# A change to a kernel

A Trainium2 kernel in raw Bass. Each change is traced through the code before it is run; then its result is given, and at the end why.

## The inputs

From the reference program:

~~~python
D_MODEL = 1024
BATCH = 1
SEQ = 256
DEPTH = 1
N_MIXERS = 4
CHUNK = 64
CONV_K = 5
PLE_DIM = 256
GDN_QK_HEADS = 8
GDN_V_HEADS = 16
GDN_HEAD_DIM = 128
GDN_KEY_WIDTH = GDN_QK_HEADS * GDN_HEAD_DIM
GDN_VAL_WIDTH = GDN_V_HEADS * GDN_HEAD_DIM
GDN_CONV_CH = 2 * GDN_KEY_WIDTH + GDN_VAL_WIDTH
GDN_IN = GDN_CONV_CH + GDN_VAL_WIDTH + 4 * GDN_V_HEADS
M2_D_INNER = 2 * D_MODEL
M2_HEAD_DIM = 64
M2_HEADS = M2_D_INNER // M2_HEAD_DIM
M2_GROUPS = 4
M2_HEADS_PER_GROUP = M2_HEADS // M2_GROUPS
M2_STATE = 128
M2_CONV_CH = M2_D_INNER + 2 * M2_GROUPS * M2_STATE
M2_IN = M2_D_INNER + M2_CONV_CH + 2 * M2_HEADS
HG_EXPAND = 128
HG_HEADS = D_MODEL // HG_EXPAND
HG_WIDTH = HG_HEADS * HG_EXPAND
HG_IN = 5 * HG_WIDTH
GLA_HEADS = 4
GLA_KEY_WIDTH = D_MODEL // 2
GLA_VAL_WIDTH = D_MODEL
GLA_K = GLA_KEY_WIDTH // GLA_HEADS
GLA_V = GLA_VAL_WIDTH // GLA_HEADS
GLA_GATE_RANK = 16
GLA_GATE_TEMP = 16.0
GLA_IN = 2 * GLA_KEY_WIDTH + 2 * GLA_VAL_WIDTH + 2 * GLA_GATE_RANK
def setup_inputs(seed=0):
    out = dict(first_inputs(seed))
    for name, value in second_inputs(seed + 1).items():
        if name != "x":
            out[name + "_2"] = value
    return out
def setup_inputs(seed=0):
    import zlib
    import numpy as np
    out = dict(_drawn_inputs(seed))
    spreads = {}
    factors = {'gdn_norm_w': 2.805,
     'moe_b_group': 8.0,
     'moe_b_router': 4.663,
     'e_norm_2': 2.729,
     'e_g_head_2': 4.725,
     'e_s_pool_2': 5.519,
     'o_norm_2': 3.845,
     'o_g_kv_2': 8.0,
     'o_g_q_2': 8.0,
     'o_g_k_2': 8.0}
    for name, (base, spread) in spreads.items():
        noise = np.random.default_rng([zlib.crc32(name.encode()), seed]).standard_normal(out[name].shape)
        drawn = base * np.exp(spread * noise) if base else spread * noise
        out[name] = jnp.asarray(drawn.astype(out[name].dtype))
    for name, factor in factors.items():
        out[name] = (out[name] * factor).astype(out[name].dtype)
    return out
~~~

## The kernel

This version passes the check below. Parts that the changes do not touch are left out, as marked.

~~~python
import numpy as np
import concourse.bass as bass
from concourse import mybir
F32 = mybir.dt.float32
ALU = mybir.AluOpType
ACT = mybir.ActivationFunctionType
AX, AXY = mybir.AxisListType.X, mybir.AxisListType.XY
P = 128
T = 256
NT = T // P
D = 1024
KT = D // P
UC = 256
QKH, VH, HD = 8, 16, 128
REP = VH // QKH
TAPS = 5
EXPERTS, TOPK, HID, GROUPS = 32, 2, 256, 4
EPG = EXPERTS // GROUPS
AH, AD = 4, 256
# ... lines 20 to 23 left out
GRP = 4
# ... lines 25 to 28 left out
RING = (15, 14, 13, 12, 11, 10, 4, 5, 9, 8, 7, 6, 16, 17, 0, 1, 2, 3, 18, 19, 20, 21, 22, 23)
# ... lines 30 to 34 left out
NSLOT = 24
# ... lines 36 to 38 left out
ARENA = 27500
U_GDN = 0
U_GOUT = U_GDN + 3 * QKH
U_MOE = U_GOUT + 8
U_PE = U_MOE + 3 * EXPERTS
U_POOL = U_PE + 5
U_EIN = U_POOL + 1
U_EOUT = U_EIN + 27
U_OIN = U_EOUT + 8
U_OOUT = U_OIN + 8
# ... lines 49 to 54 stand in the diff
    def __init__(self, sem, base, step):
        self.sem, self.base, self.step, self.n = sem, base, step, 0
    def up(self):
        self.n += self.step
        return self.sem, self.step
    def __call__(self, n):
        assert n > 0
        return self.sem, self.base + n * self.step
    def last(self):
        assert self.base + self.n > 0
        return self.sem, self.base + self.n
class Signals:
    def __init__(self, nc):
        self.nc, self.idle, self.lent = nc, {}, []
    def of(self, engine, name, step=1):
        spare = self.idle.setdefault((engine, step), [])
        sem, base = spare.pop(0) if spare else (self.nc.alloc_semaphore(name), 0)
        signal = Signal(sem, base, step)
        self.lent.append(((engine, step), signal))
        return signal
    def stage_done(self):
        for key, signal in self.lent:
            self.idle[key].append((signal.sem, signal.base + signal.n))
# ... lines 78 to 80 left out
def constants():
# ... lines 82 to 118 left out
    flat = lambda g: {k: np.ascontiguousarray(v.reshape(P, -1).astype(np.float32)) for k, v in g.items()}
    return {"common": flat(common), "delta": flat(delta), "late": flat(late), "pool": flat({"window": window})}
def const_map(group):
    at, out = 0, {}
# ... lines 123 to 126 left out
class Build:
    def __init__(self, nc, ins, out):
        self.nc, self.ins, self.out = nc, ins, out
        self.signals = Signals(nc)
        self.multiplied = [Signal(nc.alloc_semaphore(f"slot{s}_multiplied"), 0, 1) for s in range(NSLOT)]
        self.arrived = [Signal(nc.alloc_semaphore(f"slot{s}_arrived"), 0, 16) for s in range(NSLOT)]
        self.stored = Signal(nc.alloc_semaphore("output_stored"), 0, 16)
        self.ps = nc.alloc_psum_tensor("ps", [P, 8, 512], F32)
        self.slots = nc.alloc_sbuf_tensor("slots", [P, 6, KT, UC], F32)
# ... lines 136 to 164 left out
    def bank(self, b, n=512, at=0):
        return self.ps[:, b, at:at + n]
# ... lines 167 to 172 left out
    def slot(self, s):
# ... lines 174 to 181 left out
        at = 0 if s == 18 else ARENA - (16 - s) * KT * UC
# ... lines 183 to 186 left out
    def flat(self, s):
        return self.slot(s).rearrange("p a b -> p (a b)")
    def fill(self, slot, unit):
# ... lines 190 to 192 left out
        SP.dma_start(self.slot(slot), self.ins["wu"][unit]).then_inc(*self.arrived[slot].up())
    def project(self, lhs, units, halves, emptied=None, slots=(0, 1, 2, 3), base=0):
        M, groups, done = self.nc.tensor, 4 // halves, []
        for i in range(units // halves):
# ... lines 197 to 199 left out
            for h in range(halves):
                s = slots[(i * halves + h) % len(slots)]
                M.wait_ge(*self.arrived[s](self.multiplied[s].n + 1))
# ... lines 203 to 210 left out
    def turn_tensor(self, src, ktiles, banks, turned, kept):
        M = self.nc.tensor
        n = len(banks)
        for j in range(ktiles // 2):
            if j >= n:
                M.wait_ge(*kept(j - n + 1))
# ... lines 217 to 221 left out
    def turn_scalar(self, dst, ktiles, banks, turned, kept, scale=None):
        A, n = self.nc.scalar, len(banks)
        for j in range(ktiles // 2):
# ... lines 225 to 231 left out
            q.then_inc(*kept.up())
    def gdn(self):
# ... lines 234 to 247 left out
        g.S, g.R, g.U = (al(n, [P, 2, REP, P]) for n in ("S", "R", "U"))
# ... lines 249 to 253 left out
        two_w, dm_at, rows = eight(), eight(), eight()
        g.W[0], g.W[2] = whole(two_w[:, 0:1024]), whole(two_w[:, 1024:2048])
        assert late % 3 == 1
        g.dm, g.at = whole(dm_at[:, 0:1024]), whole(dm_at[:, 1024:2048])
# ... lines 258 to 271 left out
        g.raw = al("raw", [P, 4, T + TAPS - 1])
# ... lines 273 to 320 left out
    def gdn_sync(self, g):
        SP, I = self.nc.sync, self.ins
# ... lines 323 to 325 left out
        first = I["wu"][U_GDN]
        SP.dma_start(self.slots[:, 0, 0:KT // 2, :], first[:, 0:KT // 2, :]).then_inc(*g.first_in.up())
        SP.dma_start(self.slots[:, 0, KT // 2:KT, :], first[:, KT // 2:KT, :]).then_inc(*self.arrived[0].up())
        SP.dma_start(self.cst[:, :], I["c_common"]).then_inc(*g.cst_in.up())
        for dst, name in ((g.alog, "gdn_a_log"), (g.dtb, "gdn_dt_bias")):
            SP.dma_start(dst[:, :], I[name].rearrange("a d h -> a (d h)").to_broadcast([P, 32])).then_inc(
# ... lines 332 to 378 left out
    def gdn_tensor(self, g):
        M, c, bank, ps = self.nc.tensor, self.c, self.bank, self.ps
# ... lines 381 to 384 left out
        def project_half(h, j, part):
# ... lines 386 to 389 left out
            if part == 1 and (h, j) == (0, 0):
                M.wait_ge(*self.arrived[s](1))
            if part == 0:
                if (h, j) != (0, 0):
                    M.wait_ge(*self.arrived[s](self.multiplied[s].n + 1))
# ... lines 395 to 604 left out
        for part in range(2):
# ... lines 606 to 609 left out
        for h in range(QKH):
            step, ahead, next_half = h > 0, h + 1 < QKH, h + 2 < QKH
# ... lines 612 to 683 left out
        for part in (2, 3):
# ... lines 685 to 695 left out
        M, s, t = self.nc.tensor, OUT_SLOTS[0][cg], part // 2
# ... lines 697 to 708 left out
        M, s = self.nc.tensor, OUT_SLOTS[1][cg]
# ... lines 710 to 718 left out
    def gdn_scalar(self, g):
        A, bank, two, col, ps, hx = self.nc.scalar, self.bank, self.two, self.col, self.ps, g.halves
# ... lines 721 to 907 left out
        for h in range(QKH):
            step, ahead, next_half = h > 0, h + 1 < QKH, h + 2 < QKH
# ... lines 910 to 975 left out
    def gdn_vector(self, g):
        V, bank, ps, hx, c = self.nc.vector, self.bank, self.ps, g.halves, self.c
        flat = lambda a: a.rearrange("p a b i -> p (a b i)")
# ... lines 979 to 982 left out
        def bars(h):
# ... lines 984 to 988 left out
            rows = g.rowsb[h % 2].rearrange("p (a n) -> p a n", a=2) if h else ps[:, 5:7, :]
            V.tensor_tensor(by_cc(g.dm), rows, wide("bars"), ALU.subtract).then_inc(*g.barred.up())
        def conv(h, pair, tap):
            kept, done = ((g.qk_kept, g.qk_conv), (g.vr_kept, g.v_conv))[pair]
# ... lines 993 to 1133 left out
        for h in range(QKH):
            step, ahead = h > 0, h + 1 < QKH
# ... lines 1136 to 1179 left out
    def gdn_gpsimd(self, g):
        G = self.nc.gpsimd
        by_cc = lambda a: a.rearrange("p a b i -> p a (b i)")
        def copy_x(h):
# ... lines 1184 to 1186 left out
            for n, p in enumerate(g.quarters):
                d, at = n // 2, 32 * (n % 2)
# ... lines 1189 to 1223 left out
    def moe(self):
# ... lines 1225 to 1227 left out
        g.rows = al("rows", [P, 2, D])
# ... lines 1229 to 1274 left out
        g.spill_in, g.spill_hidden, g.spill_turned, g.spill_downed, g.spill_over, g.spill_silu, g.spill_kept, \
            g.spill_made, g.spill_share, g.spill_x_turned, g.spill_x_kept = (
                Signal(self.nc.alloc_semaphore(n), 0, step) for n, step in (
# ... lines 1278 to 1321 left out
    def moe_sync(self, g):
        SP, I = self.nc.sync, self.ins
# ... lines 1324 to 1336 left out
        for rows in (slice(0, KT // 2), slice(KT // 2, KT)):
# ... lines 1338 to 1347 left out
    def moe_sync_rest(self, g):
        SP, I = self.nc.sync, self.ins
        last = range(3 * EXPERTS - GRP, 3 * EXPERTS)
        for u in range(NSLOT + 8, last[0]):
            self.fill(RING[u % NSLOT], U_MOE + u)
        for b in range(2):
            for u in last:
                s = RING[u % NSLOT]
                part = lambda a: a.rearrange("p (f n) -> p f n", f=2)[:, :, b * 512:(b + 1) * 512]
# ... lines 1357 to 1364 left out
        for at, name in ((0, "ln_g"), (1, "ln_b")):
# ... lines 1366 to 1368 left out
        M, bank, c = self.nc.tensor, self.bank, self.c
# ... lines 1370 to 1405 left out
        self.projected = [self.out_done(2), self.out_done(4)] + [
            self.multiplied[OUT_SLOTS[1][cg]].last() for cg in (1, 2, 3)]
# ... lines 1408 to 1424 left out
        M, bank = self.nc.tensor, self.bank
# ... lines 1426 to 1437 left out
    def hidden_tensor(self, g, i):
        M, bank, c, FT = self.nc.tensor, self.bank, self.c, HID // P
        for half in range(2):
            if half == 1 and i > 0:
                self.scatter(g, i - 1)
            slots = self.step_slots(i, half)
# ... lines 1444 to 1475 left out
    def step_slots(self, i, j):
        slots = [RING[(12 * i + 4 * j + e) % NSLOT] for e in range(GRP)]
# ... lines 1478 to 1480 left out
    def down(self, g, i):
        M, FT = self.nc.tensor, HID // P
        slots = self.step_slots(i, 2)
# ... lines 1484 to 1500 left out
        M = self.nc.tensor
# ... lines 1502 to 1508 left out
    def last_down(self, g):
        M, FT, n = self.nc.tensor, HID // P, STEPS - 1
        slots = [RING[(12 * n + 8 + e) % NSLOT] for e in range(GRP)]
        M.wait_ge(*g.low_in(GRP))
        M.wait_ge(*g.ht_kept(STEPS))
        for b in range(2):
            if b == 1:
                for s in slots:
                    M.wait_ge(*self.arrived[s](self.multiplied[s].n + 1))
            for f in range(FT):
                for e in range(GRP):
# ... lines 1520 to 1523 left out
                    if b == 1 and f == FT - 1:
                        q.then_inc(*self.multiplied[slots[e]].up())
# ... lines 1526 to 1536 left out
        A = self.nc.scalar
# ... lines 1538 to 1567 left out
    def hidden_scalar(self, g, i):
        A = self.nc.scalar
# ... lines 1570 to 1572 left out
        A.activation(g.sg[:, :], self.bank(2, HID), ACT.Silu).then_inc(*g.silu.up())
# ... lines 1574 to 1583 left out
        A = self.nc.scalar
# ... lines 1585 to 1589 left out
        M = self.nc.tensor
# ... lines 1591 to 1597 left out
        A, var = self.nc.scalar, g.stats[:, t, 25:26]
        n = 2 * row + t + 1
        A.wait_ge(*g.var(n))
        A.activation(var, var, ACT.Ln, bias=self.col(1)).then_inc(*g.var_ln.up())
        A.wait_ge(*g.var_ln(n))
        A.activation(var, var, ACT.Exp, scale=-0.5).then_inc(*g.var_exp.up())
    def norm_kept_scalar(self, g, row, t, bank):
        A = self.nc.scalar
# ... lines 1606 to 1612 left out
        V = self.nc.vector
# ... lines 1614 to 1619 left out
    def norm_centre(self, g, row, t):
        V, st, x = self.nc.vector, g.stats, self.x[:, t]
        V.wait_ge(*g.var_exp(2 * row + t + 1))
        V.tensor_scalar(x, x, st[:, t, 24:25], st[:, t, 25:26], ALU.subtract, ALU.mult).then_inc(*g.centred.up())
    def norm_rows(self, g, row, t):
        V, x, w, b = self.nc.vector, self.x[:, t], g.rows[:, 0], g.rows[:, 1]
# ... lines 1626 to 1633 left out
        V.tensor_tensor(x, x, w, ALU.mult).then_inc(*g.step.up())
        V.wait_ge(*g.step.last())
        V.tensor_tensor(x, x, b, ALU.add).then_inc(*g.normed.up())
    def moe_vector(self, g):
        V, c, bank, m = self.nc.vector, self.c, self.bank, g.m
        NG = GROUPS + EXPERTS
        def v(q):
            q.then_inc(*g.step.up())
            V.wait_ge(*g.step.last())
# ... lines 1643 to 1649 left out
        def add_out(n, t, at, width, b):
            V.wait_ge(*self.projected[n])
            x = self.x[:, t, at:at + width]
            V.scalar_tensor_tensor(x, x, ALPHA, bank(b, width), ALU.mult, ALU.add).then_inc(*g.x_added.up())
# ... lines 1654 to 1706 left out
        V.tensor_tensor(m[:, :, 4], g.best[:, :, 1], g.best[:, :, 0], ALU.subtract).then_inc(*g.top_gap.up())
        V.tensor_tensor(e2[:, :, :], e2[:, :, :], g.best[:, :, 0:1].to_broadcast([P, NT, EPG]), ALU.subtract).then_inc(
            *g.below_top.up())
        V.tensor_tensor(e1[:, :, 0:GROUPS], gl, m[:, :, 0].unsqueeze(2).to_broadcast([P, NT, GROUPS]),
                        ALU.subtract).then_inc(*g.shifted.up())
# ... lines 1712 to 1746 left out
        V, bank = self.nc.vector, self.bank
# ... lines 1748 to 1765 left out
        V = self.nc.vector
# ... lines 1767 to 1781 left out
        M, FT, bank = self.nc.tensor, HID // P, self.bank
# ... lines 1783 to 1815 left out
        A, FT = self.nc.scalar, HID // P
# ... lines 1817 to 1830 left out
        V = self.nc.vector
# ... lines 1832 to 1841 left out
    def moe_last_tensor(self, g):
        self.last_down(g)
        self.nc.tensor.wait_ge(*g.loaded(1))
        self.nc.tensor.wait_ge(*self.arrived[4](self.multiplied[4].n + 1))
# ... lines 1846 to 1861 left out
        A = self.nc.scalar
# ... lines 1863 to 1869 left out
    def moe_end_vector(self, g):
        V = self.nc.vector
        V.wait_ge(g.spill_over.sem, 1)
        st = g.stats
        def add(t, half):
            V.wait_ge(*g.half_scattered[half](t + 1))
            x = self.x[:, t, half * 512:(half + 1) * 512]
            V.scalar_tensor_tensor(x, x, ALPHA, self.bank(4 + 2 * t + half), ALU.mult, ALU.add).then_inc(*g.step.up())
            V.wait_ge(*g.step.last())
        def stats(t, half):
            V.bn_stats(st[:, t, 6 * half:6 * half + 6], self.x[:, t, half * 512:(half + 1) * 512]).then_inc(*g.step.up())
        def variance(t):
            V.wait_ge(*g.step.last())
# ... lines 1883 to 1904 left out
        self.raw_turned, self.raw_kept, self.squared = (
            new("PE", "raw_x_turned_again"), new("ACT", "raw_x_kept_again"), new("ACT", "x_squared"))
        self.xe = self.yt[:, 0:KT, :]
# ... lines 1908 to 1916 left out
    def embed_tensor(self, g):
        M, n2 = self.nc.tensor, self.norm2
        for t in range(NT):
            for cg, s in enumerate(GATE_SLOTS):
                if t == 0:
                    M.wait_ge(*self.arrived[s](self.multiplied[s].n + 1))
# ... lines 1923 to 1935 left out
        g.projected = [self.multiplied[s].last() for s in GATE_SLOTS]
        M.wait_ge(*self.arrived[0](self.multiplied[0].n + 1))
        for c in range(4):
            M.wait_ge(*self.raw_kept(c + 1))
# ... lines 1940 to 1948 left out
        M = self.nc.tensor
# ... lines 1950 to 1955 left out
    def embed_scalar(self, g):
        A = self.nc.scalar
        def gate(cg):
            A.wait_ge(*g.projected[cg])
            A.activation(g.sg[:, cg], self.bank(4 + cg).rearrange("p (t n) -> p t n", t=NT), ACT.Sigmoid).then_inc(
                *g.gates.up())
        def keep(c):
# ... lines 1963 to 1966 left out
            q.then_inc(*self.raw_kept.up())
# ... lines 1968 to 1984 left out
    def embed_vector(self, g):
        V = self.nc.vector
        for cg in range(4):
# ... lines 1988 to 1995 left out
            V.tensor_tensor(xc, xc, g.sg[:, cg], ALU.add).then_inc(*self.embedded.up())
    def even(self):
# ... lines 1998 to 2001 left out
        self.const_views("pool", self.slots[:, 4].rearrange("p a b -> p (a b)"))
        g.ecw, g.bif = al("ecw", [P, 16, 4]), al("bif", [P, 2 * AH])
# ... lines 2004 to 2006 left out
        self.wkc = self.beside(22, UC + IH)
        self.top = self.even_top
        g.qk, g.pj = al("qk", [P, 16, T]), al("pj", [P, 5, NT, D])
        g.raw, g.cws = al("raw", [P, 8, T + 3]), al("cws", [P, 8, 4])
        g.gt = al("gt", [P, NT, 2 * AH])
        g.diag, g.rrow = al("diag", [P, NT, P]), al("rrow", [P, T])
        g.lf, g.l2, g.bc, g.ai = (al(n, [P, NT, AH]) for n in ("lf", "l2", "bc", "ai"))
        g.ab, g.arow = al("ab", [P, NT, AH, P]), al("arow", [P, AH, T])
        g.ww = (al("w0", [P, AH, P]), al("w1", [P, AH, T]))
# ... lines 2016 to 2039 stand in the diff
        self.even_sync(g)
        self.even_tensor(g)
        self.even_scalar(g)
        self.even_vector(g)
    def even_sync(self, g):
        SP, I = self.nc.sync, self.ins
        SP.wait_ge(*self.embedded(4))
        n = const_map("pool")[1]
        SP.wait_ge(*self.multiplied[4](self.arrived[4].n // 16))
        SP.dma_start(self.slots[:, 4].rearrange("p a b -> p (a b)")[:, 0:n], I["c_pool"]).then_inc(
            *self.arrived[4].up())
        SP.dma_start(g.late_at, I["c_late"]).then_inc(*g.loaded.up())
        SP.dma_start(g.ecw[:, :, :], I["ecw"]).then_inc(*g.loaded.up())
        SP.dma_start(g.bif[:, :], I["e_b_if_2"].to_broadcast([P, 2 * AH])).then_inc(*g.loaded.up())
# ... lines 2054 to 2056 left out
        for s in (20, 21):
            SP.wait_ge(*self.multiplied[s].last())
# ... lines 2059 to 2065 left out
        for s in (22, 23):
            SP.wait_ge(*self.multiplied[s].last())
# ... lines 2068 to 2071 left out
    def even_tensor(self, g):
        M, c, bank = self.nc.tensor, self.c, self.bank
        g.qk_done = [self.first_unit]
        for i in range(2):
            for s in range(4):
# ... lines 2077 to 2085 left out
                M.wait_ge(*self.arrived[s](self.multiplied[s].n + 1))
# ... lines 2087 to 2099 left out
        q.then_inc(*g.values_gates.up())
        g.projected = [g.values_gates(1)] + self.project_on(g, 1, 1)
# ... lines 2102 to 2107 left out
        for n in (2, 3):
            g.projected += self.project_on(g, n, 1)
        M.wait_ge(*g.ab_made(1))
        for h in range(AH):
# ... lines 2112 to 2114 left out
        q.then_inc(*g.a_rows.up())
        M.wait_ge(*g.silu(2))
        M.wait_ge(*g.kept(1))
        for h in range(AH):
            for k in range(2):
                M.matmul(bank(4 + h // 2, T, (h % 2) * T), g.qk[:, 2 * h + k, P:2 * P], g.qk[:, 8 + 2 * h + k, :],
                         start=(k == 0), stop=(k == 1), skip_group_check=True)
        M.wait_ge(*g.rows_kept(2))
        for h in range(AH):
            for k in range(2):
# ... lines 2125 to 2140 stand in the diff
                    q = M.matmul(bank(4 + 2 * t + h // 2, AD, (h % 2) * AD), g.wt[:, h, t + s, :],
# ... lines 2142 to 2147 stand in the diff
        pw = self.slots[:, 5].rearrange("p a b -> p (a b)").rearrange("p (g f n) -> p g f n", g=4, f=2)
        def pool(i):
            b = i % 2
            if i >= 2:
                M.wait_ge(*g.p_kept(i - 1))
            reach = P + POOL_WINDOWS[i]
            for f in range(2):
                for s, (at, n) in enumerate(((0, reach), (P, P))):
                    q = M.matmul(bank(b, n, f * T + at), g.pj[:, 4, s, (2 * i + f) * P:(2 * i + f + 1) * P],
                                 win[:, i, s, at:at + n], start=(s == 0), stop=(s == NT - 1), skip_group_check=True)
            q.then_inc(*(self.multiplied[4] if i == 3 else g.pooled).up())
        def mix(i):
            b = i % 2
            M.wait_ge(*g.p_kept(i + 1))
            if i >= 2:
                M.wait_ge(*g.zb_made(i - 1))
# ... lines 2164 to 2167 left out
            q.then_inc(*(self.multiplied[5] if i == 3 else g.mixed).up())
        def turn_pooled(j):
            M.wait_ge(*g.zb_made(j + 1))
# ... lines 2171 to 2174 left out
            q.then_inc(*g.zb_turned.up())
# ... lines 2176 to 2182 left out
        M.wait_ge(*g.hn_made(2))
# ... lines 2184 to 2188 left out
        def out_half(cg, h, t):
            s = (2 * cg + h) % 4
            if t == 0:
                M.wait_ge(*self.arrived[s](self.multiplied[s].n + 1))
            for k in range(KT):
                if (cg, h, t) == (0, 1, 0) and k % 2 == 0:
                    if k == 4:
                        turn_pooled(3)
                    M.wait_ge(*g.zb_kept(k // 2 + 1))
# ... lines 2198 to 2207 left out
        M.wait_ge(*g.za_made(1))
        self.turn_tensor(g.pj[:, 1], KT, [4, 5, 6, 7], g.za_turned, g.za_kept)
        out_half(1, 1, 1)
        M.wait_ge(*g.za_kept(4))
# ... lines 2212 to 2216 left out
            out_half(cg, 1, 0)
            out_half(cg, 1, 1)
            self.turn_columns(cg - 1)
            out_half(cg, 0, 0)
            out_half(cg, 0, 1)
    def turn_columns(self, c):
        M = self.nc.tensor
        M.wait_ge(*self.even_added(c + 1))
        for j in range(2):
            for t in range(NT):
# ... lines 2227 to 2232 stand in the diff
            if n > 3:
                M.wait_ge(*g.kept(n + s - 3))
            M.wait_ge(*self.arrived[s](self.multiplied[s].n + 1))
            for t in range(NT):
                for k in range(KT):
                    q = M.matmul(self.bank(s, UC, t * UC), self.xe[:, k, t * P:(t + 1) * P],
                                 self.slots[:, s, k, :], start=(t == 0 and k == 0), stop=(k == KT - 1),
                                 skip_group_check=True)
            q.then_inc(*self.multiplied[s].up())
            done.append(self.multiplied[s].last())
        return done
    def even_scalar(self, g):
        A, bank = self.nc.scalar, self.bank
        r = self.rms[:, 8:8 + NT]
        A.wait_ge(*g.sums_made(1))
        A.activation(r, r, ACT.Ln, scale=1.0 / D, bias=self.col(0)).then_inc(*g.st_ln.up())
        A.wait_ge(*g.st_ln(1))
        A.activation(r, r, ACT.Exp, scale=-0.5).then_inc(*g.st_exp.up())
        A.wait_ge(*g.r_spread(1))
        A.activation(g.rrow[:, :], bank(5, T), ACT.Copy).then_inc(*g.rrow_kept.up())
        for i in range(2):
            A.wait_ge(*g.convolved(8 * i + 8))
            o = g.qk[:, 8 * i:8 * i + 8, :]
            A.activation(o, o, ACT.Silu).then_inc(*g.silu.up())
        A.wait_ge(*g.projected[0])
        for t in range(NT):
            q = A.activation(g.gt[:, t], bank(5 * t, 2 * AH, UC), ACT.Copy, scale=r[:, t:t + 1])
        q.then_inc(*g.gates_kept.up())
        for t in range(NT):
            q = A.activation(g.pj[:, 0, t, 0:UC], bank(5 * t, UC), ACT.Copy, scale=r[:, t:t + 1])
        q.then_inc(*g.kept.up())
        A.preload_act_table_set("natural_log_exp_and_others")
        A.wait_ge(*g.abs_made(1))
        A.activation(g.l2[:, :, :], g.l2[:, :, :], ACT.Exp, scale=-1.0).then_inc(*g.abs_exp.up())
        A.wait_ge(*g.abs_exp(1))
        A.activation(g.l2[:, :, :], g.l2[:, :, :], ACT.Ln, bias=1.0).then_inc(*g.soft_ln.up())
        for cg in range(1, 4):
            A.wait_ge(*g.projected[cg])
            for t in range(NT):
                q = A.activation(g.pj[:, 0, t, cg * UC:(cg + 1) * UC], bank(cg, UC, t * UC), ACT.Copy,
                                 scale=r[:, t:t + 1])
            q.then_inc(*g.kept.up())
        A.wait_ge(*g.a_rows(1))
# ... lines 2276 to 2302 stand in the diff
            A.wait_ge(*(g.pool_done if i == 3 else g.pooled(i + 1)))
            A.activation(g.pT[:, 2 * b:2 * b + 2], bank(b).rearrange("p (f t) -> p f t", f=2), ACT.Copy).then_inc(
                *g.p_kept.up())
        for t in range(NT):
            A.wait_ge(*g.hn_made(t + 1))
            A.wait_ge(*g.w_made(2))
            A.wait_ge(*g.w_turned(3))
            if t > 0:
                A.wait_ge(*g.h_sq(t))
            for h in range(AH):
                q = A.activation(g.ww[1][:, h], g.hn[:, t, h], ACT.Square, accum_out=g.mm[:, 5, t, h:h + 1])
            q.then_inc(*g.h_sq.up())
        self.turn_scalar(self.yt[:, 8:16], KT, [4, 5, 6, 7], g.zb_turned, g.zb_kept, g.fcol(F_POOL))
        A.wait_ge(*g.h_sq(2))
        A.activation(g.mm[:, 5], g.mm[:, 5], ACT.Ln, scale=1.0 / AD, bias=self.col(0)).then_inc(*g.h_ln.up())
        A.wait_ge(*g.h_ln(1))
        A.activation(g.mm[:, 5], g.mm[:, 5], ACT.Exp, scale=-0.5).then_inc(*g.h_exp.up())
        self.turn_scalar(self.yt[:, 0:8], KT, [4, 5, 6, 7], g.za_turned, g.za_kept, g.fcol(F_HEAD))
        for cg in range(4):
# ... lines 2322 to 2325 left out
            A.wait_ge(*self.even_added(cg + 1))
# ... lines 2327 to 2329 left out
    def even_vector(self, g):
        V, c, bank = self.nc.vector, self.c, self.bank
        def v(q):
            q.then_inc(*g.step.up())
            V.wait_ge(*g.step.last())
        r = self.rms[:, 8:8 + NT]
        V.memset(g.raw[:, :, 0:3], 0.0).then_inc(*g.raw_clear.up())
        V.wait_ge(*self.squared(2 * 4))
        V.tensor_reduce(r, self.rms[:, 0:8].rearrange("p (t c) -> p t c", t=NT), AX, ALU.add).then_inc(
# ... lines 2339 to 2347 left out
        for i in range(2):
            if i > 0:
                V.wait_ge(*g.convolved(8))
            v(V.tensor_copy(g.cws[:, :, :], g.ecw[:, 8 * i:8 * i + 8, :]))
            for s in range(4):
                V.wait_ge(*g.qk_done[4 * i + s])
                if i > 0:
                    V.wait_ge(*g.convolved(2 * s + 2))
                V.tensor_tensor(g.raw[:, 2 * s:2 * s + 2, 3:3 + T], bank(s).rearrange("p (n t) -> p n t", n=2),
                                g.rrow[:, :].unsqueeze(1).to_broadcast([P, 2, T]), ALU.mult).then_inc(*g.raw_made.up())
                V.wait_ge(*g.raw_made(4 * i + s + 1))
                for tap in range(4):
                    for n in range(2):
                        j = 2 * s + n
                        o, src = g.qk[:, 8 * i + j, :], g.raw[:, j, tap:tap + T]
                        if tap == 0:
                            V.tensor_scalar(o, src, g.cws[:, j, 0:1], None, ALU.mult).then_inc(*g.tap.up())
                        else:
                            V.wait_ge(*g.tap(24 * i + 6 * s + 2 * (tap - 1) + n + 1))
                            V.scalar_tensor_tensor(o, src, g.cws[:, j, tap:tap + 1], o, ALU.mult, ALU.add).then_inc(
                                *(g.convolved if tap == 3 else g.tap).up())
        V.wait_ge(*g.gates_kept(1))
        v(V.tensor_tensor(g.gt[:, :, :], g.gt[:, :, :], g.bif[:, :].unsqueeze(1).to_broadcast([P, NT, 2 * AH]), ALU.add))
# ... lines 2371 to 2381 stand in the diff
            S, w = (t + 1) * P, g.ww[t]
            v(V.tensor_tensor(w[:, :, :], g.arow[:, :, 0:S], g.late[:, t, 0:S].unsqueeze(1).to_broadcast([P, AH, S]),
                              ALU.subtract))
            v(V.tensor_reduce(mm[:, 0, t], w[:, :, :], AX, ALU.max))
# ... lines 2386 to 2391 stand in the diff
                src = bank(4 + h // 2, T, (h % 2) * T) if t == 1 else bank(6, P, h * P)
                q = V.scalar_tensor_tensor(w[:, h], src, AD ** -0.5, w[:, h], ALU.mult, ALU.mult,
                                           accum_out=mm[:, 2, t, h:h + 1])
            v(q)
# ... lines 2396 to 2403 stand in the diff
            for h in range(AH):
                q = V.scalar_tensor_tensor(g.hn[:, t, h], bank(4 + 2 * t + h // 2, AD, (h % 2) * AD),
                                           mm[:, 4, t, h:h + 1], og[:, h], ALU.mult, ALU.mult)
            q.then_inc(*g.hn_made.up())
        for i in range(4):
            V.wait_ge(*(g.mix_done if i == 3 else g.mixed(i + 1)))
            cols = g.pj[:, 2, :, i * UC:(i + 1) * UC]
            V.tensor_tensor(cols, cols, bank(2 + i % 2).rearrange("p (t n) -> p t n", t=NT), ALU.mult).then_inc(
                *g.zb_made.up())
        V.wait_ge(*g.h_exp(1))
        for t in range(NT):
            za = g.pj[:, 1, t].rearrange("p (h d) -> p h d", h=AH)
            for h in range(AH):
                q = V.scalar_tensor_tensor(za[:, h], g.hn[:, t, h], mm[:, 5, t, h:h + 1], za[:, h],
                                           ALU.mult, ALU.mult)
        q.then_inc(*g.za_made.up())
        for i in range(4):
            V.wait_ge(*g.out_done[i])
            cols = self.x[:, :, i * UC:(i + 1) * UC]
            V.tensor_tensor(cols, cols, bank(i).rearrange("p (t n) -> p t n", t=NT), ALU.add).then_inc(
# ... lines 2424 to 2486 left out
    def odd_sync(self, g):
        SP, I = self.nc.sync, self.ins
# ... lines 2489 to 2499 left out
    def odd_tensor(self, g):
        M, c, bank = self.nc.tensor, self.c, self.bank
        M.wait_ge(*self.arrived[5](self.multiplied[5].n + 1))
# ... lines 2503 to 2539 left out
        def queries(i):
            M.wait_ge(*self.arrived[i](self.multiplied[i].n + 1))
# ... lines 2542 to 2565 left out
        def gates(part):
            u, n, k0 = part // 4, part % 4 // 2, 4 * (part % 2)
            if part % 4 == 0:
                M.wait_ge(*self.arrived[u](self.multiplied[u].n + 1))
# ... lines 2570 to 2590 left out
        def turn_weights(n):
            t, lg = n // 4, g.lgs[n % 2]
            M.wait_ge(*(g.shared(n + 1) if t == 0 else g.exps(n + 1)))
            if n > 0:
                M.wait_ge(*g.p_kept(n))
            else:
                M.wait_ge(*g.expand_kept(4))
            for j in range(4):
                for s in range(t + 1):
                    q = M.transpose(bank(2 + j // 2, P, ((j % 2) * 2 + s) * P), lg[:, j, s * P:(s + 1) * P],
                                    c["ident"])
            q.then_inc(*g.p_turned.up())
        def values(n):
            t, i = n // 4, n % 4
            M.wait_ge(*g.p_kept(n + 1))
            if n == 4:
                M.wait_ge(*g.z_kept(1))
            if n == 6:
                M.wait_ge(*g.z_kept(3))
            for k in (2 * i, 2 * i + 1):
                for s in range(t + 1):
                    for h in (2 * k, 2 * k + 1):
                        r = slice(CD * (h % 2), CD * (h % 2) + CD)
                        q = M.matmul(self.ps[r, 4 + 2 * t + k // 4, (k % 4) * P:(k % 4 + 1) * P],
                                     g.vv[:, s, h * CD:(h + 1) * CD], g.pt[:, h % 4, s, :], start=(s == 0),
                                     stop=(s == t), skip_group_check=True)
            q.then_inc(*g.products.up())
# ... lines 2618 to 2625 left out
        def out_product(i, t, k0):
            if t == 0 and k0 == 0:
                M.wait_ge(*self.arrived[i](self.multiplied[i].n + 1))
# ... lines 2629 to 2643 left out
        M.wait_ge(*self.arrived[4](self.multiplied[4].n + 1))
# ... lines 2645 to 2654 left out
        M.wait_ge(*self.arrived[5](self.multiplied[5].n + 1))
# ... lines 2656 to 2662 left out
        for n in range(4 * NT - 1):
# ... lines 2664 to 2668 left out
            if n == 4 * NT - 2:
                M.wait_ge(*g.first_kept(1))
# ... lines 2671 to 2689 left out
    def odd_scalar(self, g):
        A, bank = self.nc.scalar, self.bank
        r = self.rms[:, 8:8 + NT]
        A.wait_ge(*g.sums_made(1))
        A.activation(r, r, ACT.Ln, scale=1.0 / D, bias=self.col(0)).then_inc(*g.st_ln.up())
        A.wait_ge(*g.st_ln(1))
        A.activation(r, r, ACT.Exp, scale=-0.5).then_inc(*g.st_exp.up())
# ... lines 2697 to 2737 left out
        def expand(s, t, dst):
            b0 = 2 * (s - 4) + 4 * t
            A.wait_ge(*g.expanded(2 * (s - 4) + t + 1))
            A.activation(dst[:, t].rearrange("p (b n) -> p b n", b=2), self.ps[:, b0:b0 + 2], ACT.Copy).then_inc(
# ... lines 2742 to 2750 left out
        def weights(n):
# ... lines 2752 to 2758 left out
        def keep_weights(n):
# ... lines 2760 to 2766 left out
            q.then_inc(*g.p_kept.up())
# ... lines 2768 to 2785 left out
        A.activation(qn, qn, ACT.Exp, scale=-0.5).then_inc(*g.q_exp.up())
# ... lines 2787 to 2795 left out
    def odd_vector(self, g):
        V, c, bank = self.nc.vector, self.c, self.bank
        def v(q):
            q.then_inc(*g.step.up())
            V.wait_ge(*g.step.last())
# ... lines 2801 to 2803 left out
        V.tensor_reduce(r, self.rms[:, 0:8].rearrange("p (t c) -> p t c", t=NT), AX, ALU.add).then_inc(
# ... lines 2805 to 2816 left out
        for t in range(NT):
# ... lines 2818 to 2833 left out
            V.tensor_tensor(mk, wk, g.late[:, t, 0:S], ALU.subtract).then_inc(*g.masked.up())
# ... lines 2835 to 2839 left out
        V.tensor_reduce(g.sh[:, :, :], squares, AX, ALU.add).then_inc(*g.squares.up())
# ... lines 2841 to 2876 left out
        part = lambda a, t, half: a[:, 4 * half:4 * half + 4, t * P:(t + 1) * P]
        def out_rows(t, half, src):
# ... lines 2879 to 2881 left out
            V.tensor_tensor(part(g.ot, t, half), src, part(g.zt, t, half), ALU.mult).then_inc(*g.out_made.up())
# ... lines 2883 to 2943 left out
    A = {}
# ... lines 2945 to 2952 left out
        heads.append(np.stack([pack_units(q)[0, 0] for q in parts]))
# ... lines 2954 to 2997 left out
def arrays_of(inputs):
    I = {k: np.asarray(v) for k, v in inputs.items()}
    A = layout(I)
    for k in KEEP:
        A[k] = I[k]
# ... lines 3003 to 3012 left out
    A = arrays_of(inputs)
# ... lines 3014 to 3018 left out
~~~

## The check

Each version is built for the chip and then run in the instruction-level simulator with its race detector on. The run must end, and the outputs must be finite and agree with the reference within bounds. A version can fail by a data race, a semaphore race, a deadlock, NaN or inf, wrong values, a read of memory that it has not written, or a refusal by the build. The simulator fills memory that was never written with NaN and refuses most reads of bytes that still belong to an earlier tile.

## Change 1, to the kernel above

~~~diff
--- before.py
+++ after.py
@@ -49,6 +49,7 @@
 U_UK = U_OOUT + 4
 U_QI = U_UK + 2
 UNITS = U_QI + 1
+PAIRS = 8
 F_ENORM, F_ONORM, F_HEAD, F_POOL, F_KV, F_Q, F_K = 0, 8, 16, 24, 32, 34, 35
 FEATS = 36
 class Signal:
@@ -2016,24 +2017,32 @@
         g.wt, g.mm, g.hn = al("wt", [P, AH, 3, P]), al("mm", [P, 8, NT, AH]), al("hn", [P, NT, AH, AD])
         g.pT = al("pooled", [P, 4, T])
         g.wvg = self.beside(20, UC + 2 * AH)
+        HK = KT // 2
+        g.rows_mixed = g.hn[:, :, :, :].rearrange("p t h d -> p (t h d)").rearrange("p (s k i) -> p s k i", s=4, k=HK)
+        quarter = lambda a: a.rearrange("p (k n) -> p k n", k=HK)
+        raw = g.raw[:, :, :].rearrange("p a b -> p (a b)")
+        g.mixes = [[quarter(self.flat(20 + b)[:, 0:HK * UC]), quarter(self.flat(20 + b)[:, HK * UC:2 * HK * UC]),
+                    quarter(raw[:, b * HK * UC:(b + 1) * HK * UC])] for b in range(2)]
+        g.u1, g.u2, g.u3 = (g.pT[:, n, :] for n in range(3))
         g.fcol = lambda at: (lambda k: g.feat[:, at + k:at + k + 1])
         g.late = self.c["late"].rearrange("p (t s) -> p t s", t=NT)
         g.loaded = new("SP", "even_inputs_in", 16)
         g.values_in = new("SP", "first_values_weights_in", 16)
         (g.r_spread, g.values_gates, g.sums, g.a_rows, g.scores, g.w_turned, g.values, g.pooled, g.mixed, g.zb_turned,
-         g.za_turned) = (
+         g.za_turned, g.pair_products) = (
             new("PE", n) for n in ("norms_spread", "values_and_gates", "gate_sums", "a_rows", "scores", "weights_turned",
-                                   "values_product", "pooled", "pool_mixed", "zb_turned", "za_turned"))
+                                   "values_product", "pooled", "pool_mixed", "zb_turned", "za_turned", "pair_products"))
         (g.st_ln, g.st_exp, g.rrow_kept, g.gates_kept, g.abs_exp, g.soft_ln, g.silu, g.kept, g.rows_kept, g.m_exp,
-         g.w_exp, g.w_kept, g.o_sig, g.p_kept, g.h_sq, g.h_ln, g.h_exp, g.zb_kept, g.za_kept) = (
+         g.w_exp, g.w_kept, g.first_kept, g.p_kept, g.h_sq, g.h_ln, g.h_exp, g.zb_kept, g.za_kept) = (
             new("ACT", n) for n in ("st_ln", "st_exp", "norms_kept", "gates_kept", "abs_exp", "soft_ln", "qk_silu",
-                                    "product_kept", "rows_kept", "m_exp", "w_exp", "weights_kept", "o_sigmoid",
+                                    "product_kept", "rows_kept", "m_exp", "w_exp", "weights_kept", "first_product_kept",
                                     "pooled_kept", "h_squares", "h_ln", "h_exp", "zb_kept", "za_kept"))
         (g.sums_made, g.diag_made, g.raw_made, g.step, g.raw_clear, g.abs_made, g.lf_made, g.tap, g.convolved, g.ab_made, g.top_made, g.den_made,
-         g.w_made, g.hn_made, g.zb_made, g.za_made, self.even_added) = (
+         g.w_made, g.hn_made, g.zb_made, g.za_made, self.even_added, g.rows_made, g.mix_made, g.folds) = (
             new("DVE", n) for n in ("square_sums_made", "diagonal_made", "raw_made", "vector_step", "raw_cleared", "abs_made", "forget_made", "tap_done",
                                     "convolved", "a_spread", "top_made", "denominator_made", "weights_made",
-                                    "hn_made", "zb_made", "za_made", "even_added"))
+                                    "hn_made", "zb_made", "za_made", "even_added", "row_sums_made", "weight_sums_made",
+                                    "pair_folded"))
         self.x_turned, self.x_kept, self.x_squared, self.odd_in = (
             new("PE", "odd_raw_x_turned"), new("ACT", "odd_raw_x_kept"), new("ACT", "odd_x_squared"),
             new("SP", "odd_inputs_in", 16))
@@ -2125,16 +2134,14 @@
                 q = M.matmul(bank(6, P, h * P), g.qk[:, 2 * h + k, 0:P], g.qk[:, 8 + 2 * h + k, 0:P],
                              start=(k == 0), stop=(k == 1), skip_group_check=True)
         q.then_inc(*g.scores.up())
-        for n in (4, 12):
-            for b in range(2):
-                g.projected += self.project_on(g, n + 4 * b)
-        M.wait_ge(*g.w_made(2))
-        M.wait_ge(*g.kept(20))
-        for t, s, b in ((0, 0, 0), (1, 0, 1), (1, 1, 2)):
+        g.pair_in, g.pair_done = [], []
+        for p in range(PAIRS):
+            self.project_pair(g, p)
+        def turn_weights(t, s, b):
             for h in range(AH):
                 q = M.transpose(bank(b, P, h * P), g.ww[t][:, h, s * P:(s + 1) * P], c["ident"])
             q.then_inc(*g.w_turned.up())
-        for t in range(NT):
+        def values(t):
             M.wait_ge(*g.w_kept(1 if t == 0 else 3))
             for h in range(AH):
                 for s in range(t + 1):
@@ -2142,6 +2149,15 @@
                                  g.pj[:, 0, s, h * AD:(h + 1) * AD], start=(s == 0), stop=(s == t),
                                  skip_group_check=True)
             q.then_inc(*g.values.up())
+        M.wait_ge(*g.w_made(2))
+        M.wait_ge(*g.kept(19))
+        turn_weights(0, 0, 0)
+        turn_weights(1, 0, 1)
+        M.wait_ge(*g.folds(5 * PAIRS - 1))
+        turn_weights(1, 1, 3)
+        values(0)
+        values(1)
+        M.wait_ge(*g.kept(20))
         M.wait_ge(*self.arrived[4](self.multiplied[4].n + 1))
         M.wait_ge(*self.arrived[5](self.multiplied[5].n + 1))
         win = c["window"].rearrange("p (g s t) -> p g s t", g=4, s=NT)
@@ -2227,6 +2243,42 @@
                 q = M.transpose(self.bank(4 + c, P, j * T + t * P), self.x[:, t, (2 * c + j) * P:(2 * c + j + 1) * P],
                                 self.c["ident"])
         q.then_inc(*self.x_turned.up())
+    def project_pair(self, g, p):
+        M, xe, HK = self.nc.tensor, self.xe, KT // 2
+        a, b = 2 * (p % 2), 2 * (p % 2) + 1
+        first, second, third, fourth = (self.bank(n, UC) for n in range(4))
+        t1, t2, t4 = g.mixes[p % 2]
+        def product(into, rows, weights, more=False):
+            for k in range(HK):
+                q = M.matmul(into, rows[:, k, :], weights[:, k, :], start=(k == 0 and not more), stop=(k == HK - 1),
+                             skip_group_check=True)
+            return q
+        g.pair_in.append([self.arrived[s](self.multiplied[s].n + 1) for s in (a, b)])
+        if p > 0:
+            M.wait_ge(*g.kept(2 * p + 3))
+        M.wait_ge(*g.pair_in[p][0])
+        product(first, xe[:, 0:HK, 0:P], self.slots[:, a, 0:HK]).then_inc(*g.pair_products.up())
+        if p == 0:
+            M.wait_ge(*g.kept(4))
+            M.wait_ge(*g.rows_made(4))
+        M.wait_ge(*g.mix_made(4 * p + 2))
+        product(second, g.rows_mixed[:, 1], t2).then_inc(*g.pair_products.up())
+        M.wait_ge(*g.mix_made(4 * p + 3))
+        if p > 0:
+            M.wait_ge(*g.folds(5 * p - 1))
+        product(fourth, g.rows_mixed[:, 2], self.slots[:, b, 0:HK]).then_inc(*g.pair_products.up())
+        if p > 0:
+            M.wait_ge(*g.folds(5 * p))
+        product(third, g.rows_mixed[:, 0], t1).then_inc(*g.pair_products.up())
+        M.wait_ge(*g.first_kept(p + 1))
+        product(first, xe[:, HK:KT, 0:P], self.slots[:, a, HK:KT], more=True).then_inc(*g.pair_products.up())
+        M.wait_ge(*g.mix_made(4 * p + 4))
+        M.wait_ge(*g.folds(5 * p + 2))
+        product(fourth, xe[:, HK:KT, P:2 * P], t4, more=True).then_inc(*self.multiplied[a].up())
+        M.wait_ge(*g.pair_in[p][1])
+        M.wait_ge(*g.folds(5 * p + 3))
+        product(third, g.rows_mixed[:, 3], self.slots[:, b, HK:KT], more=True).then_inc(*self.multiplied[b].up())
+        g.pair_done.append([self.multiplied[s].last() for s in (a, b)])
     def project_on(self, g, n, count=4):
         M, done = self.nc.tensor, []
         for s in range(n % 4, n % 4 + count):
@@ -2276,27 +2328,41 @@
         for b in range(2):
             A.activation(g.arow[:, 2 * b:2 * b + 2], bank(6 + b).rearrange("p (h s) -> p h s", h=2),
                          ACT.Copy).then_inc(*g.rows_kept.up())
-        for t in range(NT):
+        def keep_first(p):
+            A.wait_ge(*g.pair_products(5 * p + 1))
+            if p > 0:
+                A.wait_ge(*g.folds(5 * p - 4))
+            A.activation(g.u1, bank(0, UC), ACT.Copy).then_inc(*g.first_kept.up())
+        for t in range(NT):
+            if t == 1:
+                keep_first(0)
             A.wait_ge(*g.top_made(t + 1))
             A.activation(g.mm[:, 3, t], g.mm[:, 3, t], ACT.Exp)
             for h in range(AH):
                 q = A.activation(g.ww[t][:, h], g.ww[t][:, h], ACT.Exp, bias=g.mm[:, 1, t, h:h + 1])
             q.then_inc(*g.w_exp.up())
-        for n in range(4, 20):
-            A.wait_ge(*g.projected[n])
-            i = n - 4
-            dst = g.pj[:, 1 + 2 * (i // 8):3 + 2 * (i // 8)].rearrange("p s t n -> p (s t) n")[
-                :, (i % 8 // 4) * 2:(i % 8 // 4) * 2 + 2, (i % 4) * UC:(i % 4 + 1) * UC]
-            for t in range(NT):
-                q = A.activation(dst[:, t], bank(i % 4, UC, t * UC), ACT.Silu if i < 8 else ACT.Copy,
-                                 scale=r[:, t:t + 1])
-            q.then_inc(*g.kept.up())
-        for b in range(3):
-            A.wait_ge(*g.w_turned(b + 1))
-            A.activation(g.wt[:, :, b], bank(b).rearrange("p (h j) -> p h j", h=AH), ACT.Copy).then_inc(
+        def keep_pair(p, part):
+            func = (ACT.Silu, ACT.Silu, ACT.Sigmoid, ACT.Copy)[p // 2]
+            dst = g.pj[:, 1 + p // 2, :, p % 2 * 2 * UC:(p % 2 + 1) * 2 * UC]
+            if part == 0:
+                A.wait_ge(*g.pair_products(5 * p + 5))
+                A.activation(dst[:, 0, 0:UC], bank(0, UC), func, scale=r[:, 0:1]).then_inc(*g.kept.up())
+                A.wait_ge(*g.folds(5 * p + 4))
+                A.activation(dst[:, 1], dst[:, 1], func, scale=r[:, 1:2])
+            else:
+                A.wait_ge(*g.folds(5 * p + 5))
+                A.activation(dst[:, 0, UC:2 * UC], dst[:, 0, UC:2 * UC], func, scale=r[:, 0:1]).then_inc(*g.kept.up())
+        for p in range(PAIRS):
+            if p > 0:
+                keep_first(p)
+            keep_pair(p, 0)
+            if p + 1 < PAIRS:
+                keep_pair(p, 1)
+        for n, b in enumerate((0, 1, 3)):
+            A.wait_ge(*g.w_turned(n + 1))
+            A.activation(g.wt[:, :, n], bank(b).rearrange("p (h j) -> p h j", h=AH), ACT.Copy).then_inc(
                 *g.w_kept.up())
-        A.wait_ge(*g.kept(20))
-        A.activation(g.pj[:, 3], g.pj[:, 3], ACT.Sigmoid).then_inc(*g.o_sig.up())
+        keep_pair(PAIRS - 1, 1)
         A.preload_act_table_set("natural_log_exp_and_others")
         for i in range(4):
             b = i % 2
@@ -2371,11 +2437,57 @@
         V.scalar_tensor_tensor(g.l2[:, :, :], fg, -1.0, fg, ALU.mult, ALU.max).then_inc(*g.abs_made.up())
         V.wait_ge(*g.soft_ln(1))
         V.scalar_tensor_tensor(g.lf[:, :, :], fg, 0.0, g.l2[:, :, :], ALU.min, ALU.subtract).then_inc(*g.lf_made.up())
+        HK, xe, mixed = KT // 2, self.xe, g.rows_mixed
+        V.wait_ge(*self.raw_kept(4))
+        V.tensor_tensor(mixed[:, 0], xe[:, 0:HK, P:2 * P], xe[:, HK:KT, P:2 * P], ALU.add).then_inc(*g.rows_made.up())
+        V.tensor_tensor(mixed[:, 2], xe[:, 0:HK, 0:P], xe[:, 0:HK, P:2 * P], ALU.subtract).then_inc(*g.rows_made.up())
+        V.wait_ge(*g.rows_made(1))
+        V.tensor_tensor(mixed[:, 1], mixed[:, 0], xe[:, 0:HK, 0:P], ALU.subtract).then_inc(*g.rows_made.up())
+        V.wait_ge(*g.rows_made(3))
+        V.tensor_tensor(mixed[:, 3], xe[:, HK:KT, 0:P], mixed[:, 1], ALU.subtract).then_inc(*g.rows_made.up())
+        def mix_weights(p):
+            a, b = 2 * (p % 2), 2 * (p % 2) + 1
+            b11, b21, b12, b22 = (self.slots[:, s, k:k + HK] for s in (a, b) for k in (0, HK))
+            t1, t2, t4 = g.mixes[p % 2]
+            if p < 2:
+                V.wait_ge(*g.convolved(16))
+                V.wait_ge(*g.values_gates(1))
+            else:
+                V.wait_ge(*g.pair_done[p - 2][0])
+            V.wait_ge(*g.pair_in[p][0])
+            V.wait_ge(*g.pair_in[p][1])
+            V.tensor_tensor(t1, b12, b11, ALU.subtract).then_inc(*g.mix_made.up())
+            V.wait_ge(*g.mix_made(4 * p + 1))
+            V.tensor_tensor(t2, b22, t1, ALU.subtract).then_inc(*g.mix_made.up())
+            V.tensor_tensor(b12, b22, b12, ALU.subtract).then_inc(*g.mix_made.up())
+            V.wait_ge(*g.mix_made(4 * p + 2))
+            V.tensor_tensor(t4, b21, t2, ALU.subtract).then_inc(*g.mix_made.up())
+        def fold(p, n):
+            dst = g.pj[:, 1 + p // 2, :, p % 2 * 2 * UC:(p % 2 + 1) * 2 * UC]
+            if n == 0:
+                V.wait_ge(*g.pair_products(5 * p + 2))
+                V.wait_ge(*g.first_kept(p + 1))
+                V.tensor_tensor(g.u2, g.u1, bank(1, UC), ALU.add).then_inc(*g.folds.up())
+            elif n == 1:
+                V.wait_ge(*g.pair_products(5 * p + 3))
+                V.wait_ge(*g.folds(5 * p + 1))
+                V.tensor_tensor(g.u3, g.u2, bank(3, UC), ALU.add).then_inc(*g.folds.up())
+            elif n == 2:
+                V.wait_ge(*g.pair_products(5 * p + 4))
+                V.wait_ge(*g.folds(5 * p + 2))
+                V.tensor_tensor(dst[:, 1, UC:2 * UC], g.u3, bank(2, UC), ALU.add).then_inc(*g.folds.up())
+            elif n == 3:
+                V.wait_ge(*g.pair_done[p][0])
+                V.tensor_tensor(dst[:, 1, 0:UC], g.u2, bank(3, UC), ALU.add).then_inc(*g.folds.up())
+            else:
+                V.wait_ge(*g.pair_done[p][1])
+                V.tensor_tensor(dst[:, 0, UC:2 * UC], g.u2, bank(2, UC), ALU.add).then_inc(*g.folds.up())
         V.wait_ge(*g.sums(1))
         v(V.tensor_copy(g.bc[:, :, :], bank(4, 2 * AH).rearrange("p (t n) -> p t n", t=NT)))
         v(V.tensor_tensor(g.ai[:, :, :], g.gt[:, :, 0:AH], g.bc[:, :, :], ALU.subtract))
         V.tensor_copy(g.ab[:, :, :, :], g.ai[:, :, :].unsqueeze(3).to_broadcast([P, NT, AH, P])).then_inc(
             *g.ab_made.up())
+        mix_weights(0)
         V.wait_ge(*g.rows_kept(2))
         mm = g.mm
         for t in range(NT):
@@ -2386,6 +2498,8 @@
             v(V.tensor_scalar(mm[:, 0, t], mm[:, 0, t], 0.0, None, ALU.max))
             v(V.tensor_scalar(mm[:, 1, t], mm[:, 0, t], -1.0, None, ALU.mult))
             V.tensor_tensor(mm[:, 3, t], mm[:, 1, t], g.bc[:, t], ALU.subtract).then_inc(*g.top_made.up())
+            if t == 1:
+                fold(0, 0)
             V.wait_ge(*g.w_exp(t + 1))
             V.wait_ge(*g.scores(1))
             for h in range(AH):
@@ -2396,8 +2510,15 @@
             v(V.scalar_tensor_tensor(mm[:, 4, t], mm[:, 2, t], -1.0, mm[:, 2, t], ALU.mult, ALU.max))
             v(V.tensor_tensor(mm[:, 4, t], mm[:, 4, t], mm[:, 3, t], ALU.max))
             V.reciprocal(mm[:, 4, t], mm[:, 4, t]).then_inc(*g.w_made.up())
+        for p in range(PAIRS):
+            for n in range(1 if p == 0 else 0, 3):
+                fold(p, n)
+            if p + 1 < PAIRS:
+                mix_weights(p + 1)
+            fold(p, 3)
+            fold(p, 4)
         V.wait_ge(*g.w_made(2))
-        V.wait_ge(*g.o_sig(1))
+        V.wait_ge(*g.kept(16))
         for t in range(NT):
             V.wait_ge(*g.values(t + 1))
             og = g.pj[:, 3, t].rearrange("p (h d) -> p h d", h=AH)
~~~

### Trace

1. Hunks in order.
- `PAIRS = 8`.
- `even` setup: `rows_mixed` laid over `g.hn`. `mixes[b]` puts t1 and t2 in slot 20+b and t4 in `g.raw`. `u1..u3` lie over `g.pT`. New signals are `pair_products`, `first_kept` (replacing `o_sig`), `rows_made`, `mix_made` and `folds`.
- Tensor: sixteen `project_on` units become eight `project_pair`. The weight turns use banks 0, 1, 3. Waits are on `kept(19)`, `folds(39)`, `kept(20)`.
- New `project_pair`: banks 0 to 3, slots a and b.
- Scalar: `keep_first`, `keep_pair`, `w_kept` from banks 0, 1, 3. The separate Sigmoid goes.
- Vector: row sums, `mix_weights`, `fold`, and `kept(16)` in place of `o_sig(1)`.

2. Algebra. With A11 = `xe[0:HK,0:P]`, A12 = `xe[HK:KT,0:P]`, A21 and A22 the same for the second rows: mixed 0 is S1=A21+A22, mixed 1 is S2=S1-A11, mixed 2 is S3=A11-A21, mixed 3 is S4=A12-S2. The comprehension runs s outer and k inner, so b11,b21 come from slot a and b12,b22 from slot b. T1=B12-B11, T2=B22-T1, T3=B22-B12 (in place over B12), T4=B21-T2.
Bank 0 gets A11·B11+A12·B21=C11. u2=P1+S2·T2 and u3=u2+S3·T3. `dst[1,UC:]`=u3+S1·T1=C22. Bank 3 then holds S3T3+A22·T4, so u2+bank 3=C21, the sign agreeing with T4=B21-T2. Bank 2 holds S1T1+S4·B22, so u2+bank 2=C12. All four blocks are the Winograd forms.

3. Destinations. The old unit i went to `pj` index 1+i//4, column (i%4)·UC. Pair p carries i=2p,2p+1, giving index 1+p//2 and column (p%2)·2UC. Old functions: Silu for pj 1,2; Copy then Sigmoid for pj 3; Copy for pj 4. The new tuple gives Silu, Silu, Sigmoid, Copy by p//2. The scale r is per token and applied after folding, which is linear. Equal.

4. Sizes. `hn` is 2·4·256=2048 columns, and the view is 4·4·128=2048. `raw` is 8·259=2072, of which 2048 are used. A slot is 8·256=2048, used as 1024+1024. `pT` rows have 256 columns and three are used. No new SBUF is taken.

5. PSUM accumulation. P2, P4 and P3 use `more=True`, so no start. Does another start hit the same bank in between? Bank 0 is P1,P2; bank 1 is P6; bank 3 is P7,P4; bank 2 is P5,P3. None intervenes. The Trainium skill's PSUM page allows a synchronised read of a partial sum mid-group, and says vector and scalar accesses leave the bits alone, so the resumed products add.

6. Bank hand-over, counts per pair: `pair_products` 5, `folds` 5, `kept` 2 after an initial 4.
p=0: P1 into bank 0 follows `kept(1)`, waited for before the scores. P6 waits `kept(4)`, which covers banks 1 to 3.
p=3: P1 waits `kept(9)`, pair 2's part 0 (4+4+1=9), the bank 0 read. P6 on bank 1 needs `folds(11)`; pair 2's P4 already waited `folds(12)`. P7 waits `folds(14)`, pair 2's fold 3 of bank 3. P5 waits `folds(15)`, fold 4 of bank 2. P2 waits `first_kept(4)`, the u1 copy. P4 waits `folds(17)`, fold 1 of bank 3. P3 waits `folds(18)`, fold 2 of bank 2.
Readers: fold 3 waits `multiplied[a]`, fold 4 waits `multiplied[b]`, part 0 waits `pair_products(20)`. At each moment the engines are on different banks.
p=7: `kept(19)` is part 0, freeing bank 0. `folds(39)` frees bank 3. Bank 1 was freed by `folds(37)`. Bank 2 is next written by mixing, after `kept(20)`, itself after `folds(40)`.

7. Scratch u1..u3. `keep_first(p)` waits `folds(5p-4)`, fold 0 of p-1: u1 is free. Fold 0 waits `first_kept(p+1)`. Fold 1 waits `folds(5p+1)` for u2, and fold 2 waits `folds(5p+2)` for u3. Can fold (p+1,0) overwrite u2 while fold (p,4) reads it? Scalar issues `keep_first(p+1)` after waiting `folds(5p+5)`, or after `kept` part 1, which waits the same; the vector wait on `first_kept(p+2)` therefore closes it. The later pooled write into `pT` follows `kept(20)`.

8. Weight mixes. T2 waits for T1. T3 overwrites b12 after T1's read finished through `mix_made(4p+1)`. T4 waits for T2. PE takes t2 at 4p+2, T3 at 4p+3, t1 by then complete, and t4 at 4p+4. Refill of slot a needs `multiplied[a]`, whose product waited `mix_made(4p+4)`; slot b's is later still. So vector reads and the in-place write precede any refill that waits on multiplied; the body of `fill` is left out, but one increment per unit is kept.
Reuse of t1, t2, t4: pair p waits `pair_done[p-2][0]`, P4, the last of the three consumers in PE order (matmuls complete in order by the TensorE page).
First use: slot 20/21 held `wvg`, last read by the product signalling `values_gates(1)`, which is waited. `raw` was last read by the convolution, and `convolved(16)` is waited. Whether anything else lives in 20/21 depends on `beside`, left out.

9. Row sums. xe is written by scalar and `raw_kept(4)` is waited. Mixed 1 waits `rows_made(1)`; mixed 3 waits `rows_made(3)`, and the third increment is S2. PE waits `rows_made(4)` before P6; P1 needs only xe. `hn` is rewritten after `values(t+1)`, issued on PE after all pairs. `yt[:,0:8]` is rewritten only after `za_made`. `raw_kept` belongs to an earlier stage; if its semaphore is lent again it stays on the scalar engine and counts up from the old base, so `>=` is still true only after those four.

10. Deadlock. Vector reaches `mix_weights(0)` after `ab_made`; slots 0 and 1 refill after PE's earlier projections, which precede PE's wait on `ab_made`. At t=1 vector issues `top_made(2)`, then fold(0,0) waits P6 and `first_kept(1)`. Scalar does keep_first(0) before waiting `top_made(2)`, needing only P1, after the scores. The scores need `silu(2)`, `kept(1)`, `rows_kept(2)`, all earlier. PE then stops at `folds(2)`, issued after `w_made(2)`, which needs `w_exp(2)`. No cycle.
Middle: mix_weights(p+1) waits a refill of pair p-1's slots, freed by P3 of p-1, needing `folds(5p-2)`, long issued. PE's pair p+1 P7 waits fold(p,3), which waits P4 of p, needing only `folds(5p+2)`, before the mix.
End: `w_kept` needs turns, which need `kept(19)`, issued, and `folds(39)`, which needs no scalar work. `keep_pair(7,1)` follows. Open-ended.

11. Late readers. `kept(16)`=4+12 is part 1 of pair 5, so `pj[3]` is sigmoided; the unsignalled `dst[:,1]` activation precedes it on the strict FIFO scalar queue. Turn n writes banks 0,1,3 and is copied to `wt` 0,1,2, matching `t + s`. The products writing banks 4 to 7 follow `w_made(2)`. `g.projected` now has 4 entries, and the printed scalar uses read 0 to 3.

12. Legality. Each fold has one PSUM input, on vector; the mixes are SBUF only, all from partition 0; f32 throughout, so one Winograd level loses little precision.

13. Weighing. No fault was found in the printed lines. The riskiest new access is the in-place `b12` write and the t1/t2 writes over slots 20/21, closed by `mix_made(4p+1)`, `values_gates(1)` and `pair_done[p-2][0]`. What remains is the unseen occupancy of 20/21 and the semaphore total. The forecast is a pass.

Verdict before the run: it passes the check (chance of passing: 84 in 100).

### Result

The version passed the check. It also gave the right result on a Trainium2 chip.

## Why change 1 passed

A near version failed with a data race:

~~~text
PsumBankConflict: PSUM bank conflict (core 0): DVE READ(ps) and the earlier PE WRITE(ps) both use PSUM bank 1, partitions 0-31, and nothing orders them: the earlier instruction is PE instruction #4439 and engine DVE is only synchronized with PE instructions through #4435.
Prior Instruction I-9754 :  PE Matmult out=[dt.float32@ps_set+512:[[4096, 128], [1, 256]]] in=[dt.float32@extra_set+768:[[8192, 128], [1, 256]], dt.float32@arena_set+23704:[[27500, 128], [1, 128]]] start_tensor_calc=False stop_tensor_calc=True tile_size=(128, 128) tile_position=(0, 0)  update:S[v_turned]++1
[cut]
~~~

From that version to this one (the hunks that bear on the fault; 5 others are left out):

~~~diff
--- before.py
+++ after.py
@@ -2246,31 +2247,36 @@
         M, xe, HK = self.nc.tensor, self.xe, KT // 2
         a, b = 2 * (p % 2), 2 * (p % 2) + 1
-        first, second, third, fourth = (self.bank(n, UC, at) for n in (a, b) for at in (0, UC))
+        first, second, third, fourth = (self.bank(n, UC) for n in range(4))
         t1, t2, t4 = g.mixes[p % 2]
-        def product(into, rows, weights, opens=False):
+        def product(into, rows, weights, more=False):
             for k in range(HK):
-                q = M.matmul(into, rows[:, k, :], weights[:, k, :], start=(opens and k == 0), stop=(k == HK - 1),
+                q = M.matmul(into, rows[:, k, :], weights[:, k, :], start=(k == 0 and not more), stop=(k == HK - 1),
                              skip_group_check=True)
             return q
         g.pair_in.append([self.arrived[s](self.multiplied[s].n + 1) for s in (a, b)])
-        if p > 1:
-            M.wait_ge(*g.kept(2 * p + 2))
+        if p > 0:
+            M.wait_ge(*g.kept(2 * p + 3))
         M.wait_ge(*g.pair_in[p][0])
-        product(first, xe[:, 0:HK, 0:P], self.slots[:, a, 0:HK], opens=True)
+        product(first, xe[:, 0:HK, 0:P], self.slots[:, a, 0:HK]).then_inc(*g.pair_products.up())
         if p == 0:
+            M.wait_ge(*g.kept(4))
             M.wait_ge(*g.rows_made(4))
         M.wait_ge(*g.mix_made(4 * p + 2))
         product(second, g.rows_mixed[:, 1], t2).then_inc(*g.pair_products.up())
         M.wait_ge(*g.mix_made(4 * p + 3))
-        product(fourth, g.rows_mixed[:, 2], self.slots[:, b, 0:HK], opens=True).then_inc(*g.pair_products.up())
+        if p > 0:
+            M.wait_ge(*g.folds(5 * p - 1))
+        product(fourth, g.rows_mixed[:, 2], self.slots[:, b, 0:HK]).then_inc(*g.pair_products.up())
+        if p > 0:
+            M.wait_ge(*g.folds(5 * p))
         product(third, g.rows_mixed[:, 0], t1).then_inc(*g.pair_products.up())
-        M.wait_ge(*g.folds(5 * p + 1))
-        product(first, xe[:, HK:KT, 0:P], self.slots[:, a, HK:KT]).then_inc(*g.pair_products.up())
+        M.wait_ge(*g.first_kept(p + 1))
+        product(first, xe[:, HK:KT, 0:P], self.slots[:, a, HK:KT], more=True).then_inc(*g.pair_products.up())
         M.wait_ge(*g.mix_made(4 * p + 4))
         M.wait_ge(*g.folds(5 * p + 2))
-        product(fourth, xe[:, HK:KT, P:2 * P], t4).then_inc(*self.multiplied[a].up())
+        product(fourth, xe[:, HK:KT, P:2 * P], t4, more=True).then_inc(*self.multiplied[a].up())
         M.wait_ge(*g.pair_in[p][1])
         M.wait_ge(*g.folds(5 * p + 3))
-        product(third, g.rows_mixed[:, 3], self.slots[:, b, HK:KT]).then_inc(*self.multiplied[b].up())
+        product(third, g.rows_mixed[:, 3], self.slots[:, b, HK:KT], more=True).then_inc(*self.multiplied[b].up())
         g.pair_done.append([self.multiplied[s].last() for s in (a, b)])
     def project_on(self, g, n, count=4):
@@ -2442,25 +2464,23 @@
             V.tensor_tensor(t4, b21, t2, ALU.subtract).then_inc(*g.mix_made.up())
         def fold(p, n):
-            a, b = 2 * (p % 2), 2 * (p % 2) + 1
             dst = g.pj[:, 1 + p // 2, :, p % 2 * 2 * UC:(p % 2 + 1) * 2 * UC]
             if n == 0:
-                V.wait_ge(*g.pair_products(4 * p + 1))
-                V.tensor_copy(g.u3, bank(a, UC)).then_inc(*g.step.up())
-                V.wait_ge(*g.step.last())
-                V.tensor_tensor(g.u2, g.u3, bank(a, UC, UC), ALU.add).then_inc(*g.folds.up())
+                V.wait_ge(*g.pair_products(5 * p + 2))
+                V.wait_ge(*g.first_kept(p + 1))
+                V.tensor_tensor(g.u2, g.u1, bank(1, UC), ALU.add).then_inc(*g.folds.up())
             elif n == 1:
-                V.wait_ge(*g.pair_products(4 * p + 2))
+                V.wait_ge(*g.pair_products(5 * p + 3))
                 V.wait_ge(*g.folds(5 * p + 1))
-                V.tensor_tensor(g.u3, g.u2, bank(b, UC, UC), ALU.add).then_inc(*g.folds.up())
+                V.tensor_tensor(g.u3, g.u2, bank(3, UC), ALU.add).then_inc(*g.folds.up())
             elif n == 2:
-                V.wait_ge(*g.pair_products(4 * p + 3))
+                V.wait_ge(*g.pair_products(5 * p + 4))
                 V.wait_ge(*g.folds(5 * p + 2))
-                V.tensor_tensor(dst[:, 1, UC:2 * UC], g.u3, bank(b, UC), ALU.add).then_inc(*g.folds.up())
+                V.tensor_tensor(dst[:, 1, UC:2 * UC], g.u3, bank(2, UC), ALU.add).then_inc(*g.folds.up())
             elif n == 3:
                 V.wait_ge(*g.pair_done[p][0])
-                V.tensor_tensor(dst[:, 1, 0:UC], g.u2, bank(b, UC, UC), ALU.add).then_inc(*g.folds.up())
+                V.tensor_tensor(dst[:, 1, 0:UC], g.u2, bank(3, UC), ALU.add).then_inc(*g.folds.up())
             else:
                 V.wait_ge(*g.pair_done[p][1])
-                V.tensor_tensor(dst[:, 0, UC:2 * UC], g.u2, bank(b, UC), ALU.add).then_inc(*g.folds.up())
+                V.tensor_tensor(dst[:, 0, UC:2 * UC], g.u2, bank(2, UC), ALU.add).then_inc(*g.folds.up())
         V.wait_ge(*g.sums(1))
         v(V.tensor_copy(g.bc[:, :, :], bank(4, 2 * AH).rearrange("p (t n) -> p t n", t=NT)))
~~~

The likeliest place to break is a PSUM bank shared by PE and DVE within a pair. The near version gave a pair two banks, `bank(n, UC, at) for n in (a, b)`. Fold 1 waited for the fourth product (`pair_products(4 * p + 2)`) and then read `bank(b, UC, UC)`, while PE went straight on with the third product into columns 0 to 255 of the same bank.

The message fits. The PE write is at `ps_set+512`, bank 1 from column 0, 256 wide, an even pair's `third`. DVE is synchronized through #4435 and the write is #4439, the last of the four third-product matmuls. The update's name is a reused semaphore. The reader is likely fold 1, as DVE's instruction is not printed.

The columns are disjoint, but the rule, from the message and the Trainium skill's PSUM page, is by bank and 32-partition quadrant. That page reports such pairs raising an error on trn2.

Here `self.bank(n, UC) for n in range(4)` gives each product its own bank: fold 1 reads bank 3 while the third product writes bank 2. PE returns to bank 3 only after `folds(5 * p + 2)` and to bank 2 after `folds(5 * p + 3)`. The next pair waits for `folds(5 * p - 1)` and `folds(5 * p)`.

The trace in hindsight. Step 6 decided it, following all four banks with counts that recount correctly (pair 3: 9, 14, 15, 17, 18).
Step 6 "Bank 1 was freed by `folds(37)`": the read of bank 1 is fold 0 of pair 7, `folds(36)`; 37 is the count PE waited for before P4, and it covers 36.
Step 9 "P1 needs only xe": P1 also reads `self.slots[:, a, 0:HK]`, behind `pair_in[p][0]`.
Step 10 "needing only `folds(5p+2)`": the fourth bank's second product also waits for `mix_made(4 * p + 4)` and follows `first_kept(p + 1)`.
Step 10 "`folds(39)`, which needs no scalar work": PE reaches that product only past `first_kept(8)`, a scalar copy. It is issued earlier, so no cycle arises.
Steps 8 and 13 left the occupancy of slots 20 and 21 open, and step 9 rested partly on how semaphores are lent again. The pass settles these for the simulator, and the chip gave the right result.

To carry over. When a change splits products into partial sums folded by another engine, list for every fold which bank PE writes next and the wait between them, by bank and quadrant, since disjoint columns of one bank still conflict.
